# A change to a kernel

A Trainium2 kernel in raw Bass. Each change is traced through the code before it is run; then its result is given, and at the end why.

## The inputs

From the reference program:

~~~python
D_MODEL = 1024
BATCH = 1
SEQ = 512
DEPTH = 2
DEC_BATCH = 1
DEC_SEQ = 64
PAST_LEN = 256
CHUNK = 64
Q_BLOCK = 128
H_A = 8
HD_A = 64
W_A = H_A * HD_A
H_B = 8
HD_B = 64
W_B = H_B * HD_B
H_IDX = 8
D_IDX = 64
MAX_SELECT = 256
N_BUCKETS = 32
MAX_DISTANCE = 128
LN_EPS = 1e-5
ALPHA = (2 * DEPTH) ** 0.25
BETA = (8 * DEPTH) ** -0.25
SB_SCALE = HD_A ** -0.5
ATT_SCALE = HD_B ** -0.5
SPLIT_SIZES = (W_A, W_A, W_A, W_A, W_B, HD_B, HD_B, W_B, H_IDX * D_IDX, D_IDX, H_IDX, D_MODEL, D_MODEL)
D_IN = 4 * W_A + 2 * W_B + 2 * HD_B + H_IDX * D_IDX + D_IDX + H_IDX + 2 * D_MODEL
kernel_name = 'stickbreak_dsa_hybrid_stream_step'
_drawn_inputs = setup_inputs
def setup_inputs(seed: int = 0) -> dict:
    key = jax.random.key(seed)
    ks = jax.random.split(key, 18)
    nrm = jax.random.normal
    f32 = jnp.float32
    col_scale = jnp.concatenate([jnp.full((n,), s, f32) for n, s in zip(
        SPLIT_SIZES, (1.0, 1.0, BETA, 1.0, 1.0, 1.0, BETA, 1.0, 1.0, 1.0, 1.0, 1.0, 1.0))])
    return {
        'x_prompt': nrm(ks[0], (BATCH, SEQ, D_MODEL), f32),
        'x_sample': nrm(ks[1], (DEC_BATCH, DEC_SEQ, D_MODEL), f32),
        'cache_sb_k': nrm(ks[2], (DEPTH, DEC_BATCH, PAST_LEN, H_A, HD_A), f32),
        'cache_sb_v': BETA * nrm(ks[3], (DEPTH, DEC_BATCH, PAST_LEN, H_A, HD_A), f32),
        'cache_dsa_k': nrm(ks[4], (DEPTH, DEC_BATCH, PAST_LEN, HD_B), f32),
        'cache_dsa_v': BETA * nrm(ks[5], (DEPTH, DEC_BATCH, PAST_LEN, HD_B), f32),
        'cache_idx_k': nrm(ks[6], (DEPTH, DEC_BATCH, PAST_LEN, D_IDX), f32),
        'ln_in_g': 1.0 + 0.02 * nrm(ks[7], (D_MODEL,), f32),
        'ln_in_b': 0.02 * nrm(ks[8], (D_MODEL,), f32),
        'w_in': nrm(ks[9], (DEPTH, D_MODEL, D_IN), f32) * (D_MODEL ** -0.5) * col_scale,
        'b_in': 0.02 * nrm(ks[10], (DEPTH, D_IN), f32),
        'w_proj_a': nrm(ks[11], (DEPTH, W_A, D_MODEL), f32) * (W_A ** -0.5),
        'w_proj_b': nrm(ks[12], (DEPTH, W_B, D_MODEL), f32) * (W_B ** -0.5),
        'w_out': nrm(ks[13], (DEPTH, D_MODEL, D_MODEL), f32) * (D_MODEL ** -0.5) * BETA,
        'ln_g': 1.0 + 0.02 * nrm(ks[14], (DEPTH, D_MODEL), f32),
        'ln_b': 0.02 * nrm(ks[15], (DEPTH, D_MODEL), f32),
        'rel_bias': 0.2 * nrm(ks[16], (N_BUCKETS, H_B), f32),
    }
def setup_inputs(seed=0):
    import zlib
    import numpy as np
    out = dict(_drawn_inputs(seed))
    spreads = {}
    factors = {'cache_sb_k': 8.0,
     'cache_sb_v': 8.0,
     'cache_dsa_k': 5.506,
     'cache_dsa_v': 4.447,
     'cache_idx_k': 4.958,
     'ln_in_g': 2.79,
     'ln_in_b': 2.923,
     'w_proj_b': 3.886,
     'rel_bias': 8.0}
    for name, (base, spread) in spreads.items():
        noise = np.random.default_rng([zlib.crc32(name.encode()), seed]).standard_normal(out[name].shape)
        drawn = base * np.exp(spread * noise) if base else spread * noise
        out[name] = __import__('jax').numpy.asarray(drawn.astype(out[name].dtype))
    for name, factor in factors.items():
        out[name] = (out[name] * factor).astype(out[name].dtype)
    return out
~~~

## The kernel

This version passes the check below. Parts that the changes do not touch are left out, as marked.

~~~python
import numpy as np
import concourse.bass as bass
from concourse import mybir
from contextlib import ExitStack
D = 1024
DEPTH = 2
SEQ = 512
DEC = 64
PAST = 256
TOK = DEC + SEQ
KEYS = PAST + TOK
NH = 8
HD = 64
W = NH * HD
# ... lines 15 to 18 left out
SCALE = HD ** -0.5
N_BUCKETS = 32
MAX_DISTANCE = 128
K8 = D // 128
HALF = TOK // 2
PAIRS = NH // 2
# ... lines 25 to 28 left out
SP_CLAMP = 40.0
SEL_PROMPT = min(256, SEQ // 4)
SEL_SAMPLE = min(256, (PAST + DEC) // 4)
REL = 384
# ... lines 33 to 40 left out
UNITS = ([("KI", 0)] + [("QI", m) for m in range(4)] + [("KV", 0)]
# ... lines 42 to 47 left out
CHUNKS = ([("KI", 0, 1), ("QI", 0, 2), ("QI", 1, 2), ("KV", 0, 1)]
# ... lines 49 to 53 left out
FIRST_UNIT = [sum(c[2] for c in CHUNKS[:n]) for n in range(NC + 1)]
# ... lines 55 to 67 left out
    return sum(1 for k, _ in UNITS[:u] if k != "PR")
BIAS_COL = {"QA": 0, "KA": 4, "VA": 8, "GA": 12, "QB": 16, "KV": 20, "GB": 21, "QI": 25, "KI": 29, "RA": 30, "RB": 38}
NBIAS = 46
# ... lines 71 to 74 left out
BT_ORDER = IDX + [("p", 0)]
N_B = len(BT_ORDER) * NH
def tile_of(kind, i):
    if kind == "s":
        return 0, 0, DEC, 0, PAST + DEC, 0, 0
    at = sum(128 * (j + 1) for j in range(i))
    return i + 1, DEC + 128 * i, 128, PAST + DEC, 128 * (i + 1), 320 + at - 128, 320 + at
N_SC = 320 + 256 + 384 + 512
N_MASK = 320 + 128 + 256 + 384 + 512
# ... lines 84 to 91 stand in the diff
    (y_prompt, y_sample, sbk_p, sbv_p, dk_p, dv_p, ik_p, sbk_s, sbv_s, dk_s, dv_s, ik_s) = outs
    scratch = nc.dram_tensor("rel_bias_rows", [128, NH, REL], f32, kind="Internal").ap()
    ctx = ExitStack()
    with ctx:
        def sb(name, shape, dt):
            return ctx.enter_context(nc.sbuf_tensor(name, shape, dt))
        def sem(name):
            return ctx.enter_context(nc.semaphore(name))
        x_nat = sb("x_nat", [128, 5, D], f32)
        xT_hi = sb("xT_hi", [128, K8, TOK], f32r)
        xT_lo = sb("xT_lo", [128, K8, TOK], f32r)
        raw = [sb(f"raw{s}", [128, 2048], f32) for s in range(2)]
        w_hi = [sb(f"w_hi{s}", [128, 1024], f32r) for s in range(2)]
        w_lo = [sb(f"w_lo{s}", [128, 1024], f32r) for s in range(2)]
# ... lines 106 to 112 stand in the diff
        bias = sb("bias", [128, NBIAS], f32)
        bias_q = sb("bias_q", [128, 8], f32)
        ki_nat = sb("ki_nat", [128, 5, HD + NH], f32)
        kv_nat = sb("kv_nat", [128, 7, 128], f32)
        stage = sb("stage", [128, 2, 640], f32)
        top8 = sb("top8", [128, 2, 8], f32)
        neg_max = sb("neg_max", [128, 4], f32)
        row_max = sb("row_max", [128, 4], f32)
        row_sum = sb("row_sum", [128, 4], f32)
        row_inv = sb("row_inv", [128, 4], f32)
        stats = sb("stats", [128, 5, 24], f32)
        mean_var = sb("mean_var", [128, 5, 2], f32)
        std = sb("std", [128, 5], f32)
# ... lines 126 to 138 stand in the diff
            v = attn[:, at:at + n]
            if len(shape) == 2:
                v = v.rearrange("p (a b) -> p a b", a=shape[0])
# ... lines 142 to 154 stand in the diff
        kb2 = view(o_x, 2, KEYS)
        ki2 = view(o_x + 2 * KEYS, 2, KEYS)
        score = view(o_x + 4 * KEYS, N_SC)
        tmp_T = view(o_x + 4 * KEYS + N_SC, 2, TOK)
# ... lines 159 to 174 stand in the diff
        s_const_b = sem("const_cast")
        s_rel = sem("rel_arrived")
        s_relw = sem("rel_widened")
# ... lines 178 to 198 left out
        s_zero = sem("zeros_written")
# ... lines 200 to 222 left out
        s_yb = sem("yb_evacuated")
        s_z = sem("z_done")
        s_min = sem("z_clamped")
# ... lines 226 to 231 stand in the diff
        s_ya = sem("ya_evacuated")
        s_gate = sem("y_gated")
        s_yhi = sem("y_hi_ready")
# ... lines 235 to 252 left out
        s_ka_st = [sem(f"ka_stored{s}") for s in range(2)]
        s_va_st = sem("va_stored")
        block = ctx.enter_context(nc.Block())
        def w_chunk(c, L):
            kind, n, _ = CHUNKS[c]
            slot = raw[c % 2]
# ... lines 259 to 271 left out
        def unit_views(u):
            kind, _ = UNITS[u]
            c = CHUNK_OF[u]
            at = u - FIRST_UNIT[c]
# ... lines 276 to 288 left out
        def y_head(act, L, i):
# ... lines 290 to 292 left out
            nc.scalar.activation(late_y_hi[:, i, :], qy[:, y_row(i), :],
                                 mybir.ActivationFunctionType.Copy).then_inc(s_yhi, 1)
        @block.sync
        def _(sp):
            sp.dma_start(x_nat[0:DEC, 0, :], A["x_sample"][0]).then_inc(s_xin, 16)
# ... lines 298 to 304 stand in the diff
            for L in range(DEPTH):
                for c0, c1, at, n in ((0, C_KB, 0, 128), (C_KB, C_KI, 20, 128), (C_KI, C_RA, 29, HD + NH),
                                      (C_RA, D_IN, 30, 128)):
                    r = L * NBIAS + at
                    sp.dma_start(bias_rows[r:r + (c1 - c0) // n, 0:n],
                                 A["b_in"][L, c0:c1].rearrange("(m p) -> m p", p=n)).then_inc(s_bias, 16)
            for L in range(DEPTH):
                for c in range(NC):
                    sp.wait_ge(s_lo, L * NU + 1 + (FIRST_UNIT[c - 1] if c >= 2 else 0))
                    for dst, src in w_chunk(c, L):
                        sp.dma_start(dst, src).then_inc(s_arr[c % 2], 16)
        @block.tensor
        def _(pe):
            mm = nc.tensor.matmul
# ... lines 319 to 326 left out
            nc.tensor.transpose(ps[:, 0, 0:nb], bias_rows[0:nb, :], ident[0:nb, 0:nb]).then_inc(s_biasT, 1)
            for L in range(DEPTH):
# ... lines 329 to 345 left out
                def dense(u):
                    kind, m = UNITS[u]
                    pe.wait_ge(s_lo, L * NU + u + 2)
                    _, hi, lo = unit_views(u)
# ... lines 350 to 398 left out
                for ti, (kind, i) in enumerate(IDX):
                    tt, t0, n, k0, nk, _, _ = tile_of(kind, i)
# ... lines 401 to 428 left out
                pe.wait_ge(s_zero, L * 6 + 6)
                def logits(s):
                    ti, h = divmod(s, NH)
                    kind, i = BT_ORDER[ti]
                    tt, t0, n, k0, nk, _, mk = tile_of(kind, i)
# ... lines 434 to 437 left out
                def transpose_probs(s):
                    ti, h = divmod(s, NH)
                    _, _, n, _, nk, _, _ = tile_of(*BT_ORDER[ti])
# ... lines 441 to 443 left out
                    for b in range((nk + 127) // 128):
                        kn = min(128, nk - 128 * b)
# ... lines 446 to 448 left out
                def weigh_values(p):
                    ti, m = divmod(p, PAIRS)
                    kind, i = BT_ORDER[ti]
                    _, _, n, _, nk, _, _ = tile_of(kind, i)
# ... lines 453 to 456 left out
                    for b in range(nb):
                        kn = min(128, nk - 128 * b)
                        tile = {0: 5, 1: 6, 2: 0}[b] if kind == "s" else b + 1
                        for hh in range(2):
                            last = mm(ps[64 * hh:64 * hh + 64, 6 + p % 2, 0:n], kv_nat[0:kn, tile, HD:2 * HD],
                                      prob_T[0:kn, (2 * p + hh) % 4, n * b:n * b + n],
                                      start=(b == 0), stop=(b == nb - 1))
                    last.then_inc(s_pv, 1)
                for s in range(N_B + 6):
                    if s < N_B:
                        logits(s)
                    if 3 <= s < N_B + 3:
                        transpose_probs(s - 3)
# ... lines 470 to 554 stand in the diff
                    for half in range(2):
                        u = N_WO + 2 * n + half
                        pe.wait_ge(s_lo, L * NU + u + 2)
                        if n == 0 and half == 0:
                            pe.wait_ge(s_mlo, L * 8 + 8)
                        _, hi, lo = unit_views(u)
                        for t, (t0, nt) in enumerate(TILES):
# ... lines 562 to 572 left out
        def _(act):
            act_f = nc.scalar.activation
            def norm_steps(done):
                for t in range(6):
                    if t < 5:
                        act.wait_ge(s_mv, done + t + 1)
                        act_f(std[:, t:t + 1], mean_var[:, t, 1:2], ACT.Sqrt, bias=one_eps[:, 1:2]).then_inc(s_std, 1)
                    if t >= 1:
                        act.wait_ge(s_shift, done + t)
                        row = x_nat[:, t - 1, :]
                        act_f(row, row, ACT.Identity, scale=rstd[:, t - 1:t], bias=shift[:, t - 1:t]).then_inc(s_norm, 1)
            for h in range(NH):
                act.wait_ge(s_relp, h + 1)
                act_f(rows[:, h, :], ps[:, h, 0:REL], ACT.Copy).then_inc(s_relc, 1)
# ... lines 587 to 590 left out
            act.dma_start(bias_near[:, :, :],
                          bass.AP(scratch.tensor, 127, [[NH * REL - 1, 128], [REL, NH], [1, 256]])).then_inc(s_bn, 16)
            act.wait_ge(s_biasT, 1)
            act_f(bias_all[:, :], ps[:, 0, 0:DEPTH * NBIAS], ACT.Copy).then_inc(s_biasall, 1)
            act.wait_ge(s_biasall, 1)
            for L in range(DEPTH):
                def head(u):
# ... lines 598 to 606 left out
                    src, hi, _ = unit_views(u)
                    act_f(hi, src, ACT.Copy).then_inc(s_hi, 1)
                def evacuate(u):
# ... lines 610 to 615 left out
                    def put(dst, func=ACT.Identity, b=None, scale=1.0, s=src):
                        return act_f(dst.rearrange("p (a n) -> p a n", a=2), s, func,
                                     bias=bias[0:rows_in, col:col + 1] if b is None else b, scale=scale)
                    if kind in ("KI", "KV"):
                        last = put(tmp_T[0:rows_in, 0 if kind == "KI" else 1, :])
                    elif kind == "QI":
                        last = put(qy[:, m, :])
                    elif kind == "QB":
                        last = put(qy[:, 4 + m, :], b=bias_q[:, 4 + m:5 + m], scale=SCALE)
# ... lines 625 to 634 stand in the diff
                        if m == 0:
                            act.wait_ge(s_dup, L * 64 + 64)
                        if m == 1:
# ... lines 638 to 640 left out
                        last = put(tmp_T[:, m % 2, :])
                    elif kind in ("GA", "GB"):
# ... lines 643 to 645 left out
                        else:
                            act.wait_ge(s_ka_st[i], L * 64 + 64)
# ... lines 648 to 665 left out
                act_f(bias[:, :], bias_all[:, L * NBIAS:(L + 1) * NBIAS], ACT.Copy).then_inc(s_biasq, 1)
                act.wait_ge(s_biasq, L * 3 + 1)
                act_f(bias_q[:, 0:4], bias[:, 0:4], ACT.Copy, scale=SCALE).then_inc(s_biasq, 1)
                act_f(bias_q[:, 4:8], bias[:, 16:20], ACT.Copy, scale=SCALE).then_inc(s_biasq, 1)
# ... lines 670 to 675 left out
                act_f(ki_nat[:, :, :], ps[:, 4, 0:360].rearrange("p (t c) -> p t c", t=5), ACT.Copy).then_inc(s_kinev, 1)
# ... lines 677 to 688 left out
                for ti, (kind, i) in enumerate(IDX):
                    _, _, n, _, nk, _, _ = tile_of(kind, i)
# ... lines 691 to 696 left out
                def token_major(j):
# ... lines 698 to 702 left out
                    elif kind == "KA":
                        dst = stage[:, m % 2, :].rearrange("p (t n) -> p t n", t=5)
                        if m >= 2:
                            act.wait_ge(s_ka_st[m % 2], L * 64 + 32)
# ... lines 707 to 710 left out
                    act_f(dst, src, ACT.Copy).then_inc(s_trev, 1)
# ... lines 712 to 717 left out
                def exp_row(s):
                    ti, h = divmod(s, NH)
                    _, _, n, _, nk, _, _ = tile_of(*BT_ORDER[ti])
# ... lines 721 to 725 left out
                def move_probs(s):
                    ti, h = divmod(s, NH)
                    _, _, n, _, nk, _, _ = tile_of(*BT_ORDER[ti])
# ... lines 729 to 733 left out
                    if nk % 128:
                        last = act_f(prob_T[0:nk % 128, s % 4, n * full:n * full + n],
# ... lines 736 to 738 left out
                act.wait_ge(s_mask, L * N_IDX + N_IDX)
                for s in range(N_B + 3):
                    if s < N_B:
# ... lines 742 to 778 stand in the diff
                    head(u + 2)
                    if n >= 1:
                        y_head(act, L, n - 1)
                y_head(act, L, 7)
                for u in range(U[("RA", 0)], N_WO):
# ... lines 784 to 787 left out
                    if kind == "PR":
                        act.wait_ge(s_pr, L * 8 + m + 1)
                        act_f(late_m_hi[:, m, :], qy[:, sig_slot("RA", m), :], ACT.Copy).then_inc(s_mhi, 1)
# ... lines 791 to 794 left out
        def _(dve):
            v = nc.vector
            v.memset(one_eps[:, 0:1], 1.0).then_inc(s_const_b, 1)
# ... lines 798 to 808 stand in the diff
                                rel_in[0:N_BUCKETS, h:h + 1], ALU.mult, ALU.mult).then_inc(s_relw, 1)
            def norm_stats(t, n):
                v.bn_stats(stats[:, t, 6 * n:6 * n + 6], x_nat[:, t, 256 * n:256 * n + 256]).then_inc(s_bnst, 1)
# ... lines 812 to 836 left out
            for L in range(DEPTH):
                for t, (t0, n) in enumerate(TILES):
                    for kk in range(2):
# ... lines 840 to 842 left out
                        v.tensor_tensor(xT_lo[:, 4 * kk:4 * kk + 4, t0:t0 + n],
                                        ps[:, 4 + i % 4, 0:4 * n].rearrange("p (k n) -> p k n", k=4), hi,
                                        ALU.subtract).then_inc(s_xlo, 1)
                for buf in (ki2, kb2):
                    for hh in range(2):
# ... lines 848 to 854 stand in the diff
                def accumulate(ti):
                    kind, i = IDX[ti]
                    tt, _, n, _, nk, sc, _ = tile_of(kind, i)
# ... lines 858 to 871 left out
                for ti, (kind, i) in enumerate(IDX):
                    tt, _, n, _, nk, sc, mk = tile_of(kind, i)
# ... lines 874 to 888 left out
                def masked_logits(s):
                    ti, h = divmod(s, NH)
                    _, _, n, _, nk, _, _ = tile_of(*BT_ORDER[ti])
# ... lines 892 to 902 left out
                def normalise(s):
                    ti, h = divmod(s, NH)
                    _, _, n, _, nk, _, _ = tile_of(*BT_ORDER[ti])
# ... lines 906 to 913 left out
                def yb_out(p):
                    ti, m = divmod(p, PAIRS)
                    _, t0, n, _, _, _, _ = tile_of(*BT_ORDER[ti])
                    dve.wait_ge(s_pv, L * (N_B // 2) + p + 1)
                    v.tensor_copy(qy[:, m, t0:t0 + n], ps[:, 6 + p % 2, 0:n]).then_inc(s_yb, 1)
                for s in range(N_B + 7):
                    if s < N_B:
                        masked_logits(s)
                    if 1 <= s < N_B + 1:
# ... lines 923 to 971 stand in the diff
                    dve.wait_ge(s_ev, L * (N_WO - 8) + act_evacs(u) + 1)
                    y = qy[:, y_row(i), :]
                    v.tensor_tensor(y, y, stage[:, i % 2, 0:TOK], ALU.mult).then_inc(s_gate, 1)
                for m in range(8):
                    u = U[("PR", m)]
                    dve.wait_ge(s_ev, L * (N_WO - 8) + act_evacs(u))
                    for i, kind in enumerate(("RA", "RB")):
# ... lines 979 to 981 left out
                        v.tensor_tensor(sg, sg, ps[:, 2 * (g % 2):2 * (g % 2) + 2, 0:HALF], ALU.mult).then_inc(s_mul, 1)
# ... lines 983 to 999 left out
        def _(pool):
# ... lines 1001 to 1005 left out
            for L in range(DEPTH):
                def rest(u):
                    pool.wait_ge(s_hi, L * NU + u + 1)
                    src, hi, lo = unit_views(u)
                    g.tensor_tensor(lo, src, hi.bitcast(f32), ALU.subtract).then_inc(s_lo, 1)
# ... lines 1011 to 1034 left out
                g.dma_start(ik_s[LS, 0].rearrange("o t d -> (o t) d"), ki_nat[0:DEC, 0, 0:HD]).then_inc(s_ki_st, 16)
                g.dma_start(ik_p[LS, 0].rearrange("o (t p) d -> p (o t) d", p=128), ki_nat[:, 1:5, 0:HD]).then_inc(s_ki_st, 16)
                def store(j):
                    pool.wait_ge(s_trev, L * N_TR + j + 1)
                    kind, m = TR[j]
                    if kind == "KV":
                        for c, (o_s, o_p) in enumerate(((dk_s, dk_p), (dv_s, dv_p))):
                            g.dma_start(o_s[LS, 0].rearrange("o t d -> (o t) d"),
                                        kv_nat[0:DEC, 0, HD * c:HD * c + HD]).then_inc(s_kv_st, 16)
                            g.dma_start(o_p[LS, 0].rearrange("o (t p) d -> p (o t) d", p=128),
                                        kv_nat[:, 1:5, HD * c:HD * c + HD]).then_inc(s_kv_st, 16)
                    elif kind == "KA":
                        s = stage[:, m % 2, :].rearrange("p (t n) -> p t n", t=5)
                        g.dma_start(sbk_s[LS, 0, :, 2 * m:2 * m + 2].rearrange("o t h d -> (o t) (h d)"),
                                    s[0:DEC, 0, :]).then_inc(s_ka_st[m % 2], 16)
                        g.dma_start(sbk_p[LS, 0, :, 2 * m:2 * m + 2].rearrange("o (t p) h d -> p (o t) (h d)", p=128),
                                    s[:, 1:5, :]).then_inc(s_ka_st[m % 2], 16)
                    elif m == 3:
                        g.dma_start(sbv_s[LS, 0].rearrange("o t h d -> (o t) (h d)"), v_a[0:DEC, 0, :]).then_inc(s_va_st, 16)
                        g.dma_start(sbv_p[LS, 0].rearrange("o (t p) h d -> p (o t) (h d)", p=128),
                                    v_a[:, 1:5, :]).then_inc(s_va_st, 16)
# ... lines 1056 to 1063 left out
                for s in range(N_B):
                    ti, h = divmod(s, NH)
                    kind, i = BT_ORDER[ti]
                    _, _, n, _, nk, _, mk = tile_of(kind, i)
# ... lines 1068 to 1070 left out
                    if kind == "s":
                        far, bn = PAST - 128, bias_near[0:n, h, 0:128 + DEC]
                    elif i:
                        far, bn = nk - 256, bias_near[:, h, :]
                    else:
                        far, bn = 0, bias_near[:, h, 128:256]
                    mb = mask_bias[0:n, s % 2, :]
# ... lines 1078 to 1083 stand in the diff
                    g.tensor_tensor(late_y_lo[:, i, :], qy[:, y_row(i), :], late_y_hi[:, i, :].bitcast(f32),
                                    ALU.subtract).then_inc(s_ylo, 1)
                for u in range(U[("RA", 0)], N_WO):
                    kind, m = UNITS[u]
                    if kind == "PR":
                        pool.wait_ge(s_mhi, L * 8 + m + 1)
                        g.tensor_tensor(late_m_lo[:, m, :], qy[:, sig_slot("RA", m), :],
                                        late_m_hi[:, m, :].bitcast(f32), ALU.subtract).then_inc(s_mlo, 1)
                    rest(u + 2)
                pool.wait_ge(s_mlo, L * 8 + 8)
                g.dma_start(gb[:, 0, :], A["ln_g"][LS, :].rearrange("o n -> (o n)").partition_broadcast(128)).then_inc(s_gb, 16)
                g.dma_start(gb[:, 1, :], A["ln_b"][LS, :].rearrange("o n -> (o n)").partition_broadcast(128)).then_inc(s_gb, 16)
# ... lines 1096 to 1102 left out
            g.dma_start(y_sample[0], x_nat[0:DEC, 0, :]).then_inc(s_out, 16)
# ... lines 1104 to 1107 left out
            for s in range(2):
                pool.wait_ge(s_ka_st[s], DEPTH * 64)
            pool.wait_ge(s_va_st, DEPTH * 32)
def constants():
# ... lines 1112 to 1118 left out
    half, exact = N_BUCKETS // 2, N_BUCKETS // 4
# ... lines 1120 to 1132 left out
def kernel(**inputs):
# ... lines 1134 to 1136 left out
    arrays, A = {}, {}
    given = {n: np.ascontiguousarray(inputs[n]) for n in INS} | constants()
    for name, a in given.items():
        arrays[f"in_{name}"] = a
        A[name] = nc.dram_tensor(f"in_{name}", a.shape, mybir.dt.from_np(a.dtype), kind="ExternalInput").ap()
# ... lines 1142 to 1145 left out
~~~

## The check

Each version is built for the chip and then run in the instruction-level simulator with its race detector on. The run must end, and the outputs must be finite and agree with the reference within bounds. A version can fail by a data race, a semaphore race, a deadlock, NaN or inf, wrong values, a read of memory that it has not written, or a refusal by the build. The simulator fills memory that was never written with NaN and refuses most reads of bytes that still belong to an earlier tile. The race detector takes semaphore waits and drains, with what follows from them, as order. Queue order serves between TensorE's matmuls and transposes, except in the row-tile case below; on another engine it does not order a compute instruction's write after an earlier compute instruction's read, whatever the distance. It also counts as data races, when nothing orders them, two engines on one PSUM bank and 32-partition quadrant, reads included; two matmuls from different row tiles of one tiling mode into one bank and quadrant; and two Pool instructions in which different Q7 cores both read or both write the same 16 partitions, the cores being counted from each operand's start partition. A wait on an engine's compute instruction covers its earlier compute instructions. Most reads of SBUF or PSUM bytes last written under another tensor's name are refused, padding included.

## Change 1, to the kernel above

~~~diff
--- before.py
+++ after.py
@@ -84,8 +84,16 @@
 TR = [("KV", 0)] + [("KA", m) for m in range(4)] + [("VA", m) for m in range(4)]
 TR_AFTER = {U[x] + 1: j for j, x in enumerate(TR)}
 N_TR = len(TR)
-A_BLOCKS = [3, 2, 1, 0]
-SP_AT = {3: 0, 2: 256, 1: 768, 0: 1536}
+A_CHUNKS = 3
+NP = PAIRS * A_CHUNKS
+Z_SLOTS = 3
+SP_SLOTS = 4
+Z_BLOCKS = {0: [(2, 0, 256), (3, 256, 128)], 1: [(1, 0, 384)], 2: [(0, 0, 512)]}
+Z_SAMPLE = {0: [(1, 0), (2, 1)], 1: [(0, 0)], 2: []}
+S_COL = 384
+SP_AT = {j: (c, at) for c, blocks in Z_BLOCKS.items() for j, at, _ in blocks}
+SS_AT = {b: (c, hh) for c, blocks in Z_SAMPLE.items() for b, hh in blocks}
+SS_KEYS = (128, 128, DEC)
 def build(nc, A, outs):
     f32, f32r, bf16 = mybir.dt.float32, mybir.dt.float32r, mybir.dt.bfloat16
     ALU, ACT, AX = mybir.AluOpType, mybir.ActivationFunctionType, mybir.AxisListType
@@ -106,7 +114,8 @@
         qy = sb("qy", [128, 8, TOK], f32)
         bias_near = sb("bias_near", [128, NH, 256], f32)
         mask = sb("mask", [128, N_MASK], bf16)
-        const = sb("const", [128, 5, 128], f32)
+        ident = sb("ident", [128, 128], f32)[:, :]
+        tri_r = sb("tri_r", [128, 2, 128], f32r)
         ident_b = sb("ident_b", [128, 128], bf16)
         causal_b = sb("causal_b", [128, 128], bf16)
         bias_all = sb("bias_all", [128, DEPTH * NBIAS], f32)
@@ -126,13 +135,18 @@
         rstd = sb("rstd", [128, 5], f32)
         shift = sb("shift", [128, 5], f32)
         one_eps = sb("one_eps", [128, 2], f32)
-        REGION = 2 * 8 * TOK * 2
+        REGION = 19712
         with nc.sbuf_tensor("attn", [128, REGION], f32) as attn:
             pass
+        with ExitStack() as layout:
+            layout.enter_context(nc.sbuf_tensor("below_sp", [128, REGION - 2 * SP_SLOTS * 1024], f32))
+            sp_hi = layout.enter_context(nc.sbuf_tensor("sp_hi", [128, SP_SLOTS, 2, 512], f32r))
+            sp_lo = layout.enter_context(nc.sbuf_tensor("sp_lo", [128, SP_SLOTS, 2, 512], f32r))
         late_y_hi = sb("late_y_hi", [128, 8, TOK], f32r)
         late_y_lo = sb("late_y_lo", [128, 8, TOK], f32r)
         late_m_hi = sb("late_m_hi", [128, 8, TOK], f32r)
         late_m_lo = sb("late_m_lo", [128, 8, TOK], f32r)
+        sb("above_late", [128, REGION - 4 * 8 * TOK], f32)
         def view(at, *shape):
             n = int(np.prod(shape))
             assert at + n <= REGION, (at, n)
@@ -142,13 +156,14 @@
             if len(shape) == 3:
                 v = v.rearrange("p (a b c) -> p a b c", a=shape[0], b=shape[1])
             return v
-        o_qd, o_kt = 0, PAIRS * 2 * TOK
+        o_qs, o_kt = PAIRS * SEQ, PAIRS * SEQ + PAIRS * 2 * DEC
         o_v = o_kt + PAIRS * KEYS
         o_x = o_v + 7 * W
-        q_diag = view(o_qd, PAIRS, 2, TOK)
-        past_a = view(o_qd, 2, W)
-        past_b = view(o_qd + 2 * W, 2, 128)
-        past_i = view(o_qd + 2 * W + 256, 2, 128)
+        q_a = view(0, PAIRS, SEQ)
+        q_s = view(o_qs, PAIRS, 2, DEC)
+        past_a = view(0, 2, W)
+        past_b = view(2 * W, 2, 128)
+        past_i = view(2 * W + 256, 2, 128)
         kT_a = view(o_kt, PAIRS, KEYS)
         v_a = view(o_v, 7, W)
         relu = view(o_v, 3, 512)
@@ -159,16 +174,16 @@
         prob = view(o_x + 2 * KEYS, 4, 512)
         prob_T = view(o_x + 2 * KEYS + 2048, 4, 512)
         mask_bias = view(o_x + 2 * KEYS + 4096, 2, 512)
-        e_buf = view(o_x, 2, 2, 512)
-        sp_buf = view(o_x + 2048, 2560)
-        a_buf = view(o_x + 2048 + 2560, 2, 2, 512)
-        sp_sample = stage[:, 0, 0:384]
+        e_slot = [view(o_x, 2, 512), view(o_x + 1024, 2, 512), stage[:, :, 0:512]]
+        assert o_x + 2048 + 2 * SP_SLOTS * 1024 == REGION
+        const = view(NH * REL + 64 + REL + NH * 128 + 128, 4, 128)
         rows = view(0, NH, REL)
         rel_in = view(NH * REL, NH)
         onehot = view(NH * REL + 64, REL)
         rel_wide = view(NH * REL + 64 + REL, NH, 128)
         bias_rows = view(NH * REL + 64 + REL + NH * 128, 128)
-        ident, neg_tri, neg_one, causal_f, admit_f = (const[:, n, :] for n in range(5))
+        neg_tri, neg_one, causal_f, admit_f = (const[:, n, :] for n in range(4))
+        tri, ones = (tri_r[:, n, :] for n in range(2))
         gb = qy[:, 0:4, :].rearrange("p m t -> p (m t)")[:, 0:2 * D].rearrange("p (a n) -> p a n", a=2)
         ps = ctx.enter_context(nc.psum_tensor("ps", [128, 8, 512], f32))
         s_const = sem("const_arrived")
@@ -226,6 +241,8 @@
         s_e = sem("exp_z_ready")
         s_ln = sem("log_ready")
         s_sp = sem("softplus_ready")
+        s_sphi = sem("softplus_hi_ready")
+        s_splo = sem("softplus_lo_ready")
         s_lw = sem("log_weights_done")
         s_aw = sem("weights_ready")
         s_av = sem("ya_done")
@@ -298,7 +315,8 @@
             sp.dma_start(x_nat[:, 1:5, :], A["x_prompt"][0].rearrange("(t p) d -> p t d", p=128)).then_inc(s_xin, 16)
             sp.dma_start(gb[:, 0, :], A["ln_in_g"].partition_broadcast(128)).then_inc(s_gb_in, 16)
             sp.dma_start(gb[:, 1, :], A["ln_in_b"].partition_broadcast(128)).then_inc(s_gb_in, 16)
-            sp.dma_start(const[:, :, :], A["const"]).then_inc(s_const, 16)
+            sp.dma_start(ident, A["const"][:, 0, :]).then_inc(s_const, 16)
+            sp.dma_start(const[:, :, :], A["const"][:, 1:5, :]).then_inc(s_const, 16)
             sp.dma_start(rel_in[0:N_BUCKETS, :], A["rel_bias"]).then_inc(s_rel, 16)
             sp.dma_start(onehot[0:N_BUCKETS, :], A["onehot"]).then_inc(s_rel, 16)
             sp.wait_ge(s_biasz, 1)
@@ -470,85 +488,82 @@
                     if s >= 6 and s % 2 == 0:
                         weigh_values((s - 6) // 2)
                 pe.wait_ge(s_yb, L * (N_B // 2) + N_B // 2)
-                def stick_z(q):
-                    m, r = divmod(q, 5)
-                    if q >= 3:
-                        pe.wait_ge(s_aw, L * 5 * PAIRS + q - 2)
-                    if r < 4:
-                        i = A_BLOCKS[r]
-                        n = SEQ - 128 * i
+                def stick_z(p):
+                    m, c = divmod(p, A_CHUNKS)
+                    slot = 2 * (p % Z_SLOTS)
+                    if p >= Z_SLOTS:
+                        pe.wait_ge(s_aw, L * NP + p - Z_SLOTS + 1)
+                    for n, (i, at, w) in enumerate(Z_BLOCKS[c]):
+                        keys = PAST + DEC + 128 * i
                         for hh in range(2):
-                            out = ps[:, 2 * (q % 3) + hh, 0:n]
-                            mm(out, kT_a[:, m, PAST + DEC + 128 * i:PAST + DEC + 128 * i + 128],
-                               q_diag[:, m, hh, DEC + 128 * i:TOK], start=True, stop=True)
-                            last = mm(out[:, 0:128], ident_b[:, :], causal_b[:, :], start=False, stop=True,
-                                      skip_group_check=True)
-                    else:
-                        for b in range(3):
-                            kn = 128 if b < 2 else DEC
-                            mm(ps[0:kn, 2 * (q % 3), 128 * b:128 * b + 128], kT_a[:, m, 128 * b:128 * b + kn],
-                               q_diag[:, m, :, 0:DEC], start=(b == 0), stop=True, skip_group_check=True)
+                            half = slice(64 * hh, 64 * hh + 64)
+                            mm(ps[:, slot + hh, at:at + w], kT_a[half, m, keys:keys + 128],
+                               q_a[half, m, 128 * i:SEQ], start=(n == 0), stop=True, skip_group_check=True)
+                    for b, bank in Z_SAMPLE[c]:
+                        kn = SS_KEYS[b]
+                        mm(ps[0:kn, slot + bank, S_COL:S_COL + 128], kT_a[:, m, 128 * b:128 * b + kn],
+                           q_s[:, m, :, :], start=False, stop=True, skip_group_check=True)
+                    for i, at, w in Z_BLOCKS[c]:
                         for hh in range(2):
-                            last = mm(ps[0:DEC, 2 * (q % 3), 256 + DEC * hh:256 + DEC * hh + DEC],
-                                      ident_b[0:DEC, 0:DEC], causal_b[0:DEC, 0:DEC], start=False, stop=True,
-                                      skip_group_check=True)
+                            last = mm(ps[:, slot + hh, at:at + 128], ident_b[:, :], causal_b[:, :], start=False,
+                                      stop=True, skip_group_check=True)
+                    for b, bank in Z_SAMPLE[c]:
+                        if b == 2:
+                            for hh in range(2):
+                                at = S_COL + DEC * hh
+                                last = mm(ps[0:DEC, slot + bank, at:at + DEC], ident_b[0:DEC, 0:DEC],
+                                          causal_b[0:DEC, 0:DEC], start=False, stop=True, skip_group_check=True)
                     last.then_inc(s_z, 1)
-                def stick_sum(q):
-                    m, r = divmod(q, 5)
-                    pe.wait_ge(s_sp, L * 6 * PAIRS + 6 * m + r + (2 if r == 4 else 1))
-                    if r < 4:
-                        i = A_BLOCKS[r]
-                        for hh in range(2):
+                def stick_sum(p):
+                    m, c = divmod(p, A_CHUNKS)
+                    slot = 2 * (p % Z_SLOTS)
+                    pe.wait_ge(s_splo, L * NP + p + 1)
+                    for hh in range(2):
+                        for i, at, w in Z_BLOCKS[c]:
                             for j in range(i, 4):
+                                cj, at_j = SP_AT[j]
                                 nj = SEQ - 128 * j
-                                at = SP_AT[j] + nj * hh
-                                last = mm(ps[:, 2 * (q % 3) + hh, 128 * (j - i):128 * (j - i) + nj],
-                                          neg_tri if j == i else neg_one, sp_buf[:, at:at + nj],
+                                for part in (sp_hi, sp_lo):
+                                    last = mm(ps[:, slot + hh, at + 128 * (j - i):at + 128 * (j - i) + nj],
+                                              tri if j == i else ones,
+                                              part[:, (A_CHUNKS * m + cj) % SP_SLOTS, hh, at_j:at_j + nj],
+                                              start=False, stop=True, skip_group_check=True)
+                    for b, bank in Z_SAMPLE[c]:
+                        for j in range(b, 3):
+                            cj, bank_j = SS_AT[j]
+                            for part in (sp_hi, sp_lo):
+                                last = mm(ps[0:SS_KEYS[b], slot + bank, S_COL:S_COL + 128],
+                                          (tri if j == b else ones)[0:SS_KEYS[j], 0:SS_KEYS[b]],
+                                          part[0:SS_KEYS[j], (A_CHUNKS * m + cj) % SP_SLOTS, bank_j, S_COL:S_COL + 128],
                                           start=False, stop=True, skip_group_check=True)
-                    else:
-                        for b in range(3):
-                            for j in range(b, 3):
-                                kj = 128 if j < 2 else DEC
-                                kb = 128 if b < 2 else DEC
-                                lhs = (neg_tri if j == b else neg_one)[0:kj, 0:kb]
-                                last = mm(ps[0:kb, 2 * (q % 3), 128 * b:128 * b + 128], lhs,
-                                          sp_sample[0:kj, 128 * j:128 * j + 128], start=False, stop=True,
-                                          skip_group_check=True)
                     last.then_inc(s_lw, 1)
-                def stick_values(q):
-                    m, r = divmod(q, 5)
-                    pe.wait_ge(s_aw, L * 5 * PAIRS + q + 1)
-                    if r == 0 and m >= 1:
-                        pe.wait_ge(s_ya, L * 2 * PAIRS + 2 * m - 1)
-                    if r == 4 and m >= 1:
+                def stick_values(p):
+                    m, c = divmod(p, A_CHUNKS)
+                    a = e_slot[p % Z_SLOTS]
+                    pe.wait_ge(s_aw, L * NP + p + 1)
+                    if c == 0 and m >= 1:
                         pe.wait_ge(s_ya, L * 2 * PAIRS + 2 * m)
-                    if r < 4:
-                        i = A_BLOCKS[r]
-                        n = SEQ - 128 * i
+                    for i, at, w in Z_BLOCKS[c]:
                         for hh in range(2):
                             last = mm(ps[64 * hh:64 * hh + 64, 6, 128 * i:SEQ],
                                       v_a[:, i + 1, 128 * m + 64 * hh:128 * m + 64 * hh + 64],
-                                      a_buf[:, q % 2, hh, 0:n], start=(r == 0), stop=(r == 3), skip_group_check=True)
-                        last.then_inc(s_av, 1)
-                    else:
-                        for b in range(3):
-                            kn = 128 if b < 2 else DEC
-                            tile = (5, 6, 0)[b]
-                            for hh in range(2):
-                                last = mm(ps[64 * hh:64 * hh + 64, 7, 0:DEC],
-                                          v_a[0:kn, tile, 128 * m + 64 * hh:128 * m + 64 * hh + 64],
-                                          a_buf[0:kn, q % 2, 0, 128 * b + DEC * hh:128 * b + DEC * hh + DEC],
-                                          start=(b == 0), stop=(b == 2), skip_group_check=True)
-                        last.then_inc(s_av, 1)
-                nq = 5 * PAIRS
-                for q in range(nq + 3):
-                    if 2 <= q < nq + 2:
-                        stick_sum(q - 2)
-                    if q < nq:
-                        stick_z(q)
-                    if q >= 3:
-                        stick_values(q - 3)
-                pe.wait_ge(s_aw, L * nq + nq)
+                                      a[:, hh, at:at + w], start=(i == 2), stop=(i == 0), skip_group_check=True)
+                    for b, bank in Z_SAMPLE[c]:
+                        kn, tile = SS_KEYS[b], (5, 6, 0)[b]
+                        for hh in range(2):
+                            last = mm(ps[64 * hh:64 * hh + 64, 7, 0:DEC],
+                                      v_a[0:kn, tile, 128 * m + 64 * hh:128 * m + 64 * hh + 64],
+                                      a[0:kn, bank, S_COL + DEC * hh:S_COL + DEC * hh + DEC],
+                                      start=(b == 1), stop=(b == 0), skip_group_check=True)
+                    last.then_inc(s_av, 1)
+                for p in range(NP + 3):
+                    if p < NP:
+                        stick_z(p)
+                    if p >= 3:
+                        stick_values(p - 3)
+                    if 2 <= p < NP + 2:
+                        stick_sum(p - 2)
+                pe.wait_ge(s_aw, L * NP + NP)
                 for u in range(U[("GA", 0)], N_WO):
                     dense(u)
                 for n in range(4):
@@ -625,10 +640,14 @@
                     elif kind == "QA":
                         if m == 0:
                             act.wait_ge(s_zero, L * 6 + 6)
+                        b0 = 2 * (g % 2)
                         for hh in range(2):
                             p = slice(64 * hh, 64 * hh + 64)
-                            last = put(q_diag[p, m, hh, :], b=bias_q[p, m:m + 1], scale=SCALE,
-                                       s=ps[p, 2 * (g % 2):2 * (g % 2) + 2, 0:HALF])
+                            act_f(q_s[p, m, hh, :], ps[p, b0, 0:DEC], ACT.Identity, bias=bias_q[p, m:m + 1], scale=SCALE)
+                        act_f(q_a[:, m, 0:HALF - DEC], ps[:, b0, DEC:HALF], ACT.Identity, bias=bias_q[:, m:m + 1],
+                              scale=SCALE)
+                        last = act_f(q_a[:, m, HALF - DEC:SEQ], ps[:, b0 + 1, 0:HALF], ACT.Identity,
+                                     bias=bias_q[:, m:m + 1], scale=SCALE)
                     elif kind == "KA":
                         last = put(kT_a[:, m, PAST:KEYS])
                     elif kind == "VA":
@@ -742,37 +761,21 @@
                         exp_row(s)
                     if s >= 3:
                         move_probs(s - 3)
-                nq = 5 * PAIRS
-                def log_term(q):
-                    m, r = divmod(q, 5)
-                    if r < 4:
-                        n = SEQ - 128 * A_BLOCKS[r]
-                        views = [e_buf[:, q % 2, :, 0:n]]
-                    else:
-                        views = [e_buf[0:128, q % 2, 0, 0:256], e_buf[0:DEC, q % 2, 0, 256:384]]
-                    for i, v in enumerate(views):
-                        at = L * 6 * PAIRS + 6 * m + r + i + 1
-                        act.wait_ge(s_min, at)
-                        act_f(v, v, ACT.Exp).then_inc(s_e, 1)
-                        act.wait_ge(s_e, at)
-                        act_f(v, v, ACT.Ln, bias=one_eps[0:v.shape[0], 0:1]).then_inc(s_ln, 1)
-                def weights(q):
-                    m, r = divmod(q, 5)
-                    act.wait_ge(s_lw, L * nq + q + 1)
-                    if q >= 2:
-                        act.wait_ge(s_av, L * nq + q - 1)
-                    if r < 4:
-                        n = SEQ - 128 * A_BLOCKS[r]
-                        last = act_f(a_buf[:, q % 2, :, 0:n], ps[:, 2 * (q % 3):2 * (q % 3) + 2, 0:n], ACT.Exp)
-                    else:
-                        act_f(a_buf[:, q % 2, 0, 0:256], ps[:, 2 * (q % 3), 0:256], ACT.Exp)
-                        last = act_f(a_buf[0:DEC, q % 2, 0, 256:384], ps[0:DEC, 2 * (q % 3), 256:384], ACT.Exp)
-                    last.then_inc(s_aw, 1)
-                for q in range(nq + 2):
-                    if q >= 2:
-                        weights(q - 2)
-                    if q < nq:
-                        log_term(q)
+                def log_term(p):
+                    e = e_slot[p % Z_SLOTS]
+                    act.wait_ge(s_min, L * NP + p + 1)
+                    act_f(e, e, ACT.Exp).then_inc(s_e, 1)
+                    act.wait_ge(s_e, L * NP + p + 1)
+                    act_f(e, e, ACT.Ln, bias=one_eps[:, 0:1]).then_inc(s_ln, 1)
+                def weights(p):
+                    act.wait_ge(s_lw, L * NP + p + 1)
+                    act_f(e_slot[p % Z_SLOTS], ps[:, 2 * (p % Z_SLOTS):2 * (p % Z_SLOTS) + 2, :],
+                          ACT.Exp).then_inc(s_aw, 1)
+                for p in range(NP + 2):
+                    if p >= 2:
+                        weights(p - 2)
+                    if p < NP:
+                        log_term(p)
                 for n in range(8):
                     u = U[("GA", 0)] + n
                     evacuate(u)
@@ -798,11 +801,12 @@
             v.memset(one_eps[:, 1:2], LN_EPS).then_inc(s_const_b, 1)
             v.memset(bias_rows[:, :], 0.0).then_inc(s_biasz, 1)
             v.memset(x_nat[DEC:128, 0, :], 0.0).then_inc(s_const_b, 1)
-            dve.wait_ge(s_const, 16)
+            dve.wait_ge(s_const, 32)
+            v.tensor_copy(tri_r[:, :, :], const[:, 0:2, :]).then_inc(s_const_b, 1)
             v.tensor_copy(ident_b[:, :], ident).then_inc(s_const_b, 1)
             v.tensor_copy(causal_b[:, :], causal_f).then_inc(s_const_b, 1)
             v.tensor_copy(mask[:, 320:448], admit_f).then_inc(s_const_b, 1)
-            dve.wait_ge(s_const_b, 6)
+            dve.wait_ge(s_const_b, 7)
             dve.wait_ge(s_rel, 32)
             for h in range(NH):
                 v.tensor_scalar(rel_wide[0:N_BUCKETS, h, :], neg_one[0:N_BUCKETS, :], -1.0,
@@ -848,7 +852,7 @@
                         v.memset(buf[64 * (1 - hh):64 * (1 - hh) + 64, hh, :], 0.0).then_inc(s_zero, 1)
                 dve.wait_ge(s_pastT, L + 1)
                 for hh in range(2):
-                    v.memset(q_diag[64 * (1 - hh):64 * (1 - hh) + 64, :, hh, :], 0.0).then_inc(s_zero, 1)
+                    v.memset(q_s[64 * (1 - hh):64 * (1 - hh) + 64, :, hh, :], 0.0).then_inc(s_zero, 1)
                 n_top = 0
                 dve.wait_ge(s_kinev, L + 1)
                 N_TOP = 2 * (3 * (SEL_PROMPT // 8) + SEL_SAMPLE // 8) + 3
@@ -923,49 +927,40 @@
                         normalise(s - 1)
                     if s >= 7 and s % 2 == 1:
                         yb_out((s - 7) // 2)
-                nq = 5 * PAIRS
-                def z_views(q):
-                    r = q % 5
-                    if r < 4:
-                        i = A_BLOCKS[r]
-                        n = SEQ - 128 * i
-                        return [(ps[:, 2 * (q % 3):2 * (q % 3) + 2, 0:n], e_buf[:, q % 2, :, 0:n],
-                                 sp_buf[:, SP_AT[i]:SP_AT[i] + 2 * n].rearrange("p (a n) -> p a n", a=2))]
-                    return [(ps[0:p, 2 * (q % 3), a:b], e_buf[0:p, q % 2, 0, a:b], sp_sample[0:p, a:b])
-                            for p, a, b in ((128, 0, 256), (DEC, 256, 384))]
-                def clamp(q):
-                    m, r = divmod(q, 5)
-                    dve.wait_ge(s_z, L * nq + q + 1)
-                    for z, e, _ in z_views(q):
-                        v.tensor_scalar(e, z, SP_CLAMP, None, ALU.min).then_inc(s_min, 1)
-                def softplus(q):
-                    m, r = divmod(q, 5)
-                    if r == 0 and m >= 1:
-                        dve.wait_ge(s_lw, L * nq + q - 1)
-                    if q == 4:
+                def clamp(p):
+                    dve.wait_ge(s_z, L * NP + p + 1)
+                    if p >= Z_SLOTS:
+                        dve.wait_ge(s_av, L * NP + p - Z_SLOTS + 1)
+                    elif p == Z_SLOTS - 1:
                         dve.wait_ge(s_ka_st[0], L * 64 + 64)
-                    if r == 4 and m >= 1:
-                        dve.wait_ge(s_lw, L * nq + q - 4)
-                    for i, (z, e, sp_) in enumerate(z_views(q)):
-                        dve.wait_ge(s_ln, L * 6 * PAIRS + 6 * m + r + i + 1)
-                        v.tensor_tensor(sp_, z, e, ALU.max).then_inc(s_sp, 1)
+                        dve.wait_ge(s_ka_st[1], L * 64 + 64)
+                    v.tensor_scalar(e_slot[p % Z_SLOTS], ps[:, 2 * (p % Z_SLOTS):2 * (p % Z_SLOTS) + 2, :], SP_CLAMP,
+                                    None, ALU.min).then_inc(s_min, 1)
+                def softplus(p):
+                    e = e_slot[p % Z_SLOTS]
+                    dve.wait_ge(s_ln, L * NP + p + 1)
+                    v.tensor_tensor(e, ps[:, 2 * (p % Z_SLOTS):2 * (p % Z_SLOTS) + 2, :], e, ALU.max).then_inc(s_sp, 1)
+                    if p >= SP_SLOTS:
+                        old = p - SP_SLOTS
+                        dve.wait_ge(s_lw, L * NP + old + (A_CHUNKS - 1 - old % A_CHUNKS) + 1)
+                    dve.wait_ge(s_sp, L * NP + p + 1)
+                    v.tensor_copy(sp_hi[:, p % SP_SLOTS, :, :], e).then_inc(s_sphi, 1)
                 def ya_out(m, which):
-                    dve.wait_ge(s_av, L * nq + 5 * m + (4 if which == 0 else 5))
                     if which == 0:
+                        dve.wait_ge(s_av, L * NP + A_CHUNKS * m + 2)
+                        v.tensor_copy(qy[:, 4 + m, 0:DEC], ps[:, 7, 0:DEC]).then_inc(s_ya, 1)
+                    else:
+                        dve.wait_ge(s_av, L * NP + A_CHUNKS * m + 3)
                         v.tensor_copy(qy[:, 4 + m, DEC:TOK], ps[:, 6, :]).then_inc(s_ya, 1)
-                    else:
-                        v.tensor_copy(qy[:, 4 + m, 0:DEC], ps[:, 7, 0:DEC]).then_inc(s_ya, 1)
-                for q in range(nq + 4):
-                    if 1 <= q < nq + 1:
-                        softplus(q - 1)
-                    if q < nq:
-                        if q >= 2:
-                            dve.wait_ge(s_sp, L * 6 * PAIRS + 6 * ((q - 2) // 5) + (q - 2) % 5 + (2 if (q - 2) % 5 == 4 else 1))
-                        clamp(q)
-                    if q >= 4:
-                        m, r = divmod(q - 4, 5)
-                        if r >= 3:
-                            ya_out(m, r - 3)
+                for p in range(NP + 4):
+                    if 1 <= p < NP + 1:
+                        softplus(p - 1)
+                    if p >= 4:
+                        m, c = divmod(p - 4, A_CHUNKS)
+                        if c >= 1:
+                            ya_out(m, c - 1)
+                    if p < NP:
+                        clamp(p)
                 dve.wait_ge(s_ya, L * 2 * PAIRS + 2 * PAIRS)
                 for i in range(8):
                     u = U[("GA", 0)] + i
@@ -1078,6 +1073,10 @@
                     if h < 2 and far:
                         g.tensor_copy(mb[:, 0:far], mask[0:n, mk:mk + far])
                     g.tensor_tensor(mb[:, far:nk], mask[0:n, mk + far:mk + nk], bn, ALU.add).then_inc(s_mb, 1)
+                for p in range(NP):
+                    pool.wait_ge(s_sphi, L * NP + p + 1)
+                    g.tensor_tensor(sp_lo[:, p % SP_SLOTS, :, :], e_slot[p % Z_SLOTS],
+                                    sp_hi[:, p % SP_SLOTS, :, :].bitcast(f32), ALU.subtract).then_inc(s_splo, 1)
                 for i in range(8):
                     rest(U[("GA", 0)] + 2 + i)
                     pool.wait_ge(s_yhi, L * 8 + i + 1)
~~~

### Trace

1. The hunks, in order.
- Constants: 5 blocks per pair become 3 chunks; `Z_BLOCKS`, `Z_SAMPLE`, `S_COL`, `SP_AT` and `SS_AT` are new.
- SBUF: `const` becomes `ident`, `tri_r` and an `attn` view; REGION goes from 18432 to 19712; `sp_hi`/`sp_lo` are laid over the tail of `attn`; `above_late` is added.
- Views: `q_a`, `q_s`, `e_slot` (the third is `stage`); `o_kt` moves to 2560.
- Semaphores `s_sphi` and `s_splo`; sync issues two constant DMAs on `s_const`.
- PE: `stick_z`, `stick_sum`, `stick_values` and their loop are rewritten.
- ACT: the QA evacuation, `log_term` and `weights`.
- DVE: `tri_r` copy, `q_s` zeros, `clamp`, `softplus`, `ya_out`.
- Pool: a new `sp_lo` loop.

2. Does it fit? The growth is 4096 bytes, so the sum is formed. x_nat 20480, xT 36864, raw 16384, w_hi and w_lo 16384, qy 18432, bias_near 8192, mask 3200: 119936. ident 512, tri_r 1024, ident_b and causal_b 512: 121984. bias_all 368, bias 184, bias_q 32, ki_nat 1440, kv_nat 3584, stage 5120 and the small statistics 716 give 133428. REGION adds 78848, giving 212276. The Trainium skill's SBUF page gives about 208 KiB usable, 212992. Rounding the small tensors to 32 bytes adds about 170. It fits, narrowly.

3. Do the overlays coincide? q_a 0..2048, q_s to 2560, kT_a to 5888, v_a to 9472, two e slots to 11520. `below_sp` is 19712-8192 = 11520, so sp_hi starts exactly there and sp_lo ends at 19712. The late tensors take 18432 and `above_late` 1280. The assert holds. sp_hi and sp_lo are written under their own names by DVE and Pool before PE reads them.

4. Is the moved `const` safe at 4672..5184? bias_rows ends at 4672. DVE waits `s_const` 32 before reading it and finishes before `s_relw`. kT_a later covers it, after past transposes that follow the relative-bias matmuls in the PE program. A printed wait of 16 on `s_const` no longer exists; PE lines 319 to 326 are left out. The rel matmuls' input follows DVE's wait of 32. `s_const_b` counts 2+1+1+3 = 7, as awaited. `tri` and `ones` copy neg_tri and neg_one, so the signs remain negative.

5. QA: columns 0:64 go to the two halves of `q_s`, whose other halves are zeroed after `s_pastT`; PSUM 64:288 fills q_a 0:224, and the next bank's 0:288 fills 224:512. `s_zero` still receives two increments here. Shapes agree.

6. `stick_z`, p=0: banks 0 and 1. Block 2 has `start=(n == 0)`, clearing each bank's bits over all four quadrants; block 3 at 256:384 and samples at 384:512 find bits clear and overwrite. p=1 uses banks 2 and 3, p=2 banks 4 and 5. Since 3 slots equal 3 chunks, p=11 is again banks 4 and 5. Later `start=False` matmuls add properly.

7. Do the K=64 row tiles collide? hh=0 uses rows 0..63 into the even bank and hh=1 rows 64..127 into the odd one. The odd bank 1 also receives the K=64, M=64 causal matmul from row 0. Its tiling differs from K=64, M=128, and full-row matmuls stand between; the check counts row tiles of one mode. The sum's row-0, M=64 matmuls there follow `s_splo`, hence z's completion. Row-0, M=128 sums go to banks 0 and 2, where z also came from row 0. This closes on the different modes and the waits.

8. `stick_sum`, c=1: i=1 takes j=1 from chunk 1 and j=2,3 from chunk 0; output 128*(j-i) aligns queries. Sample b=0 reads chunk 1 bank 0, then chunk 0 banks 0 and 1, with 128, 128, 64 keys. For m=1 slots are (3+cj)%4. Correct.

9. Can an sp slot be overwritten early? softplus(4) takes slot 0 and waits for `s_lw` 0+2+1 = 3, the sum of p=2, the last reader. softplus(7) waits 3+2+1 = 6. softplus(11): old=7, wait 7+1+1 = 9. Pool's sp_lo write follows `s_sphi`, which follows that wait.

10. Do these waits cycle? For p=7, DVE `clamp(7)` needs `s_av` 5. PE trip 7 issues z(7), values(4), sum(5); values(4) needs weights(4), which needs sum(4) of PE trip 6. softplus(7) on DVE trip 8 needs sum(5), which needs softplus(5) of trip 6. ACT log_term(7) follows weights(5), needing that same sum. Values(3) waits `s_ya` 2; ya_out(0,1) comes on DVE trip 6 before clamp(6), needing values(2) of PE trip 5. On the last trips 12 to 14 only earlier results are awaited. No cycle.

11. e slots: clamp(3) waits `s_av` 1; before it come sum, `s_splo` (Pool's read) and weights. DVE's own copy read is covered through `s_sphi`, so the write after read is ordered by semaphores. weights writes over e after `s_lw`. `stage` waits for both `s_ka_st` at 64 per layer, matching 2×2×16. The gates overwrite stage only after PE's later dense results.

12. Values: bank 6 starts at i=2 over 256:512; columns 128:256 and 0:128 are then overwritten on first touch by i=1 and i=0. Bank 7 runs b=1, b=2, b=0. ya_out reads bank 7 after count 3m+2 and bank 6 after 3m+3; the next pair waits for both. The order is sound.

13. The whole-slot access is the odd one. `clamp`, `softplus` and `weights` take `[:, two banks, :]`, but bank 1 partitions 64..127 at 384:512 and bank 3 at 384:512 are not written in this phase. Are they unwritten? They are the same tensor `ps`; prompt block 3 of the previous stage has nk=512 and n=128, so its logits and transposes fill 512 columns. Their bank numbers are in left-out lines. Could `weights` make inf there? Scaled logits have spread near 8 in layer 0, so exceeding 88 is unlikely, and those e cells are read by no matmul. The concern is possible, not shown.

14. Operands: Pool touches SBUF only; DVE takes one PSUM input; f32r halves are written as f32r by DVE and Pool, and hi+lo retains the precision.

15. Weighed: space, slots, counts and order all close. The riskiest new access is `weights` over stale PSUM columns; what limits it is that the previous stage's 512-wide tiles leave finite numbers, unlikely to exceed 88, and `a[0:kn, bank, ...]` never reads them. Unseen `s_const` waits remain a smaller concern. The forecast is a pass.

Verdict before the run: it passes the check (chance of passing: 73 in 100).

### Result

The version passed the check. It also gave the right result on a Trainium2 chip.

## Why change 1 passed

A near version deadlocked:

~~~text
DeadlockException: Deadlock detected!
simulate(): machine quiescent with 67 timeline(s) still parked — deadlock:
  core 0 I-100: parked on SemWait { wait: SyncWait { sync_type: semaphore, id: 114, ant_name: Some("lo_ready"), wait_mode: sem_ge_imm, wait_value: Some(27), wait_reg: None }, receive_overhead_ns: 0 }
  core 0 I-11268: parked on SemWait { wait: SyncWait { sync_type: semaphore, id: 160, ant_name: Some("ya_done"), wait_mode: sem_ge_imm, wait_value: Some(4), wait_reg: None }, receive_overhead_ns: 7 }
[cut]
~~~

From that version to this one:

~~~diff
--- before.py
+++ after.py
@@ -956,10 +956,10 @@
                     if 1 <= p < NP + 1:
                         softplus(p - 1)
-                    if p < NP:
-                        clamp(p)
                     if p >= 4:
                         m, c = divmod(p - 4, A_CHUNKS)
                         if c >= 1:
                             ya_out(m, c - 1)
+                    if p < NP:
+                        clamp(p)
                 dve.wait_ge(s_ya, L * 2 * PAIRS + 2 * PAIRS)
                 for i in range(8):
~~~

The riskiest place is the DVE loop's closed ring with PE. `clamp(6)` at L = 0 waits `s_av` for 6-3+1 = 4, so for `stick_values(3)`. That is m=1, c=0, and it waits `s_ya` for 2. The second increment is `ya_out(0, 1)`, which DVE issues on trip p=6 (p-4 = 2, c=2).

The passing order is `softplus(p - 1)`, `ya_out(m, c - 1)`, `clamp(p)`. So `ya_out(0, 1)` needs only `s_av` 3, from `stick_values(2)` on PE trip 5, and it runs before `clamp(6)` parks.

The near version put `clamp(p)` first. DVE then parked on `clamp(6)`, while the increment that PE needed stood behind it in DVE's own program. The message shows the DVE half of this: a wait on "ya_done" at 4. Among the printed L = 0 waits on `s_av`, `ya_out` asks for 2, 3, 5, 6 and so on, so only `clamp(6)` asks for 4. The "lo_ready" 27 wait is likely a consequence elsewhere. The message as printed does not show PE's wait on `s_ya`.

The deciding rule comes from the code and the message: a queue that parks on a wait cannot issue the increment placed after it.

The trace in hindsight. The forecast was right. Step 10 decided it: it named `s_ya` 2 for values(3) and placed ya_out(0,1) "on DVE trip 6 before clamp(6)", the exact order that the near version lacked, though the step worked p=7 first and the final weighing did not rank this wait.

One slip is found: step 1 lists `SP_AT` among the new names, but the removed lines already define `SP_AT`, and the change redefines it. Nothing in the forecast rests on that.

Step 4 rested on left-out PE lines for the `s_const` wait, and step 13 on left-out bank lines and a guessed logit spread. The pass shows that neither did harm for this input, though it does not confirm the spread: no race, refused read, NaN or inf was reported. The chip run also gave the right result. Step 2's claim that the tensors fit is borne out by the build, though its padding figure was an estimate.

To carry over. When a software pipeline's buffer-reuse wait moves to another engine's completion, check on the first trip where that engine's own wait needs an increment from the same queue, and confirm that increment is issued before the reuse wait.
